# A change to a kernel

A Trainium2 kernel in raw Bass. Each change is traced through the code before it is run; then its result is given, and at the end why.

## The inputs

From the reference program:

~~~python
D_MODEL = 1024
BATCH = 1
SEQ = 256
DEPTH = 1
NSA_HEADS = 8
NSA_KV_GROUPS = 2
NSA_HPG = NSA_HEADS // NSA_KV_GROUPS
NSA_HEAD_DIM = 64
CMP_LEN = 32
CMP_STRIDE = 16
CMP_HIDDEN = 256
SEL_BLOCK = 64
SEL_TOP_N = 16
N_LOCAL_SEL = 2
WINDOW = 512
Q_BLOCK = 128
RET_HEADS = 4
RET_QK_DIM = 128
RET_V_DIM = 256
RET_CHUNK = 128
ROPE_BASE = 10000.0
REL_BUCKETS = 32
REL_MAX_DIST = 128
N_GROUPS = 4
EXPERTS_PER_GROUP = 8
N_EXPERTS = N_GROUPS * EXPERTS_PER_GROUP
EXPERT_TOP_K = 2
EXPERT_FF = 256
EPS = 1e-6
NSA_Q_W = NSA_HEADS * NSA_HEAD_DIM
NSA_KV_W = NSA_KV_GROUPS * NSA_HEAD_DIM
RET_QK_W = RET_HEADS * RET_QK_DIM
RET_V_W = RET_HEADS * RET_V_DIM
SPLITS = (NSA_Q_W, 6 * NSA_KV_W, 3 * NSA_HEADS, RET_QK_W, RET_QK_W, RET_V_W, RET_V_W, D_MODEL, D_MODEL)
IN_PROJ_W = NSA_Q_W + 6 * NSA_KV_W + 3 * NSA_HEADS + 2 * RET_QK_W + 2 * RET_V_W + 2 * D_MODEL
kernel_name = 'hybrid_nsa_retention_hmoe_block'
_drawn_inputs = setup_inputs
def setup_inputs(seed: int = 0) -> dict:
    key = jax.random.key(seed)
    ks = jax.random.split(key, 24)
    f32 = jnp.float32
    def nrm(k, shape, scale):
        return jax.random.normal(k, shape, f32) * scale
    D = D_MODEL
    return {
        'x': nrm(ks[0], (BATCH, SEQ, D), 1.0),
        'rel_bias': nrm(ks[1], (REL_BUCKETS, NSA_HEADS), 0.5),
        'norm_mix': 1.0 + nrm(ks[2], (DEPTH, D), 0.01),
        'w_in': nrm(ks[3], (DEPTH, D, IN_PROJ_W), D ** -0.5),
        'cmp_pos_k': nrm(ks[4], (DEPTH, CMP_LEN, NSA_HEAD_DIM), 0.1),
        'cmp_k_w1': nrm(ks[5], (DEPTH, CMP_LEN * NSA_HEAD_DIM, CMP_HIDDEN), (CMP_LEN * NSA_HEAD_DIM) ** -0.5),
        'cmp_k_w2': nrm(ks[6], (DEPTH, CMP_HIDDEN, NSA_HEAD_DIM), CMP_HIDDEN ** -0.5),
        'cmp_pos_v': nrm(ks[7], (DEPTH, CMP_LEN, NSA_HEAD_DIM), 0.1),
        'cmp_v_w1': nrm(ks[8], (DEPTH, CMP_LEN * NSA_HEAD_DIM, CMP_HIDDEN), (CMP_LEN * NSA_HEAD_DIM) ** -0.5),
        'cmp_v_w2': nrm(ks[9], (DEPTH, CMP_HIDDEN, NSA_HEAD_DIM), CMP_HIDDEN ** -0.5),
        'ret_norm': 1.0 + nrm(ks[10], (DEPTH, RET_V_W), 0.01),
        'w_nsa_up': nrm(ks[11], (DEPTH, NSA_Q_W, D), NSA_Q_W ** -0.5),
        'w_ret_up': nrm(ks[12], (DEPTH, RET_V_W, D), RET_V_W ** -0.5),
        'w_out': nrm(ks[13], (DEPTH, D, D), D ** -0.5),
        'norm_ffn': 1.0 + nrm(ks[14], (DEPTH, D), 0.01),
        'w_router_group': nrm(ks[15], (DEPTH, D, N_GROUPS), D ** -0.5),
        'b_router_group': nrm(ks[16], (DEPTH, N_GROUPS), 0.01),
        'w_router_expert': nrm(ks[17], (DEPTH, D, N_EXPERTS), D ** -0.5),
        'b_router_expert': nrm(ks[18], (DEPTH, N_EXPERTS), 0.01),
        'moe_w_gate': nrm(ks[19], (DEPTH, N_EXPERTS, D, EXPERT_FF), D ** -0.5),
        'moe_w_up': nrm(ks[20], (DEPTH, N_EXPERTS, D, EXPERT_FF), D ** -0.5),
        'moe_w_down': nrm(ks[21], (DEPTH, N_EXPERTS, EXPERT_FF, D), EXPERT_FF ** -0.5),
        'norm_final': 1.0 + nrm(ks[22], (D,), 0.01),
    }
def setup_inputs(seed=0):
    import zlib
    import numpy as np
    out = dict(_drawn_inputs(seed))
    spreads = {}
    factors = {'norm_mix': 3.205,
     'cmp_pos_k': 23.311,
     'ret_norm': 37.26,
     'b_router_group': 40.152,
     'b_router_expert': 32.336,
     'norm_final': 180.055,
     'cmp_pos_v': 63.527,
     'norm_ffn': 8.0}
    for name, (base, spread) in spreads.items():
        noise = np.random.default_rng([zlib.crc32(name.encode()), seed]).standard_normal(out[name].shape)
        drawn = base * np.exp(spread * noise) if base else spread * noise
        out[name] = jnp.asarray(drawn.astype(out[name].dtype))
    for name, factor in factors.items():
        out[name] = (out[name] * factor).astype(out[name].dtype)
    return out
~~~

## The kernel

This version passes the check below. Parts that the changes do not touch are left out, as marked.

~~~python
from contextlib import ExitStack
import numpy as np
import concourse.bass as bass
from concourse import mybir
F32 = mybir.dt.float32
U32 = mybir.dt.uint32
ALU = mybir.AluOpType
ACT = mybir.ActivationFunctionType
AX = mybir.AxisListType.X
P = 128
D, S = 1024, 256
KT = D // P
TT = S // P
# ... lines 14 to 19 left out
RH, RQ, RV = 4, 128, 256
NG, EPG, NE, FF = 4, 8, 32, 256
EPS = 1e-6
C = 32
BE = P // C
NB = NE // BE
ROUNDS = S // C
# ... lines 27 to 29 left out
COLS = dict(q=0, kv=512, ga=1280, qr=1304, kr=1816, vr=2328, gr=3352, gate_a=4376, gate_r=5400)
# ... lines 31 to 41 left out
def shape_tables():
# ... lines 43 to 50 left out
    half = RQ // 2
    inv = (np.float32(10000.0) ** (-np.arange(half, dtype=np.float32) / np.float32(half))).astype(np.float32)
# ... lines 53 to 65 left out
    fold = np.tile(np.eye(C, dtype=np.float32), (P // C, 1))
    packed = np.concatenate([ident, mc, hm, io, rot, dec, tri, fold, io + np.float32(MEMBER)], 1)
    return dict(buckets=buckets, packed=np.ascontiguousarray(packed))
# ... lines 69 to 72 left out
C_ROT = C_IO + NE
# ... lines 74 to 76 left out
C_IOM = C_FOLD + C
C_END = C_IOM + C
# ... lines 79 to 89 left out
END_JOBS = [("urX", 3), ("urV", 4), ("urZ", 5), ("urW", 7), ("mT00", 2), ("mT01", 1), ("out0", 6), ("mT11", 0), ("out1", 5),
            ("mT10", 2), ("x2T00", 1), ("out2", 4), ("x2T01", 3), ("route0T", 2), ("route0", 0), ("out3", 1), ("x2T10", 2), ("out4", 3),
            ("pos0", 1), ("x2T11", 0), ("route1", 0), ("x2T12", 2), ("pos1", 2), ("counts", 2)]
PIECES = dict(out0=(0, 0, 512), out1=(0, 512, 1024), out2=(1, 0, 512), out3=(1, 512, 768), out4=(1, 768, 1024))
TURNED = dict(x2T00=("out0", 0, 4), x2T01=("out1", 4, 8), x2T10=("out2", 0, 4), x2T11=("out3", 4, 6), x2T12=("out4", 6, 8))
NTH = dict(vr=1, gr=2, ga=3, gb=4, un=5, ur=6)
BATCH_C = ["GU.c", "HT.c", "WT.c"]
# ... lines 97 to 103 stand in the diff
ROUND_N = [SEG_N["first"][b] + (NB - 1) * SEG_N["body"][b] + SEG_N["last"][b] for b in range(4)]
NBANK = 8
PLACE = {}
LAST_N = [0] * NBANK
_i = 0
for _job in JOBS:
    if isinstance(_job, tuple):
        _job, _b = _job
# ... lines 112 to 122 left out
DENSE = {b: (sum(list(BLOCK_COLS.values())[:i]), n) for i, (b, n) in enumerate(BLOCK_COLS.items())}
LAST_USE = dict(kv0="vs", kv1="vwg", q="qT1", qr="qr1", kr="kr1", w1k="hpk", w1v="hpv", vr0="vrW", vr1="vrW",
                gr0="grW", gr1="grW", ga0="gaW", ga1="gaW", gb0="gbW", gb1="gbW")
def build(nc, a, out):
    with ExitStack() as ctx:
        def sb(name, shape, dt=F32):
            return ctx.enter_context(nc.sbuf_tensor(name, shape, dt))
        def sem(name):
            return ctx.enter_context(nc.semaphore(name))
        bank = [ctx.enter_context(nc.psum_tensor(f"bank{i}", [P, 512], F32)) for i in range(NBANK)]
        full = [sem(f"full{i}") for i in range(NBANK)]
        emptied = [sem(f"emptied{i}") for i in range(NBANK)]
        def ps(job):
            return bank[PLACE[job][0]]
# ... lines 137 to 161 left out
        def early_small(rows, *shape):
# ... lines 163 to 166 left out
            return v.rearrange(f"p ({' '.join(names)}) -> p {' '.join(names)}", **dict(zip(names, shape)))
# ... lines 168 to 179 left out
        def small(*shape):
# ... lines 181 to 184 left out
            return v.rearrange(f"p ({' '.join(names)}) -> p {' '.join(names)}", **dict(zip(names, shape)))
# ... lines 186 to 210 left out
        late = sb("late", [P, 16])
# ... lines 212 to 223 left out
        nffn = cst[:, C_ROT:C_ROT + D]
# ... lines 225 to 230 left out
        fold = cst[:, C_FOLD:C_FOLD + C]
        iota = cst[:, C_IO:C_IO + NE]
        iota_member = cst[:, C_IOM:C_IOM + C]
# ... lines 234 to 254 left out
        o_sb = nsa[:, 1024:2048].rearrange("p (h n) -> p h n", h=2)
        m1 = cst[:, C_ROT + D:C_ROT + D + 512]
        hide = st[:, :].rearrange("p (f s) -> p f s", f=2)
        h2T = nsa[:, 0:1024].rearrange("p (k t) -> p k t", k=KT)
        xe = Tb[:, :].rearrange("p (t d) -> p t d", t=TT)
        final = pair_a[:, 0:2048].rearrange("p (t d) -> p t d", t=TT)
        squared = pair_a[:, 2048:4096].rearrange("p (t d) -> p t d", t=TT)
        xw = first_steps[:, :, 0:S]
        first_queries = first_steps[:, :, S:S + 512]
        x_squared = cst[:, C_ROT + D:C_ROT + D + 512]
# ... lines 265 to 275 left out
        s_brow, s_out, s_rep = sem("bias_rows_stored"), sem("out_stored"), sem("bias_table_repeated")
# ... lines 277 to 279 left out
        s_rs, s_rstd = sem("variance_ready"), sem("rstd_ready")
# ... lines 281 to 302 left out
        s_hch = sem("expert_vector_chain")
        s_P1, s_P6, s_P7 = sem("first_product"), sem("sixth_product"), sem("seventh_product")
        s_P1_kept, s_P6_read, s_P7_read = sem("first_product_kept"), sem("sixth_product_read"), sem("seventh_product_read")
        s_T1, s_T2, s_T3, s_T4 = (sem(f"weight_sum{i}") for i in range(1, 5))
        s_swished = sem("gate_quarter_swished")
        s_S, s_aS, s_rS = sem("h_sums"), sem("attention_sums"), sem("retention_sums")
        s_ga, s_gb = sem("attention_gate_tanh"), sem("retention_gate_tanh")
# ... lines 310 to 315 stand in the diff
                return pair_b[:, :]
            i = BLOCKS.index(block)
            return ring[:, (i % NSLOT) * SLOT:(i % NSLOT + 1) * SLOT]
        def loaded(block):
            if block == "out1":
                return s_out1, 16
            i = BLOCKS.index(block)
# ... lines 323 to 339 left out
        def weights_of(group):
            return dict(un=("upn",), ur=("upr0", "upr1")).get(group, (group + "0", group + "1"))
        def results(group):
# ... lines 343 to 345 left out
            return v[:, 0, 0:512], v[:, 0, 512:D], v[:, 1, 0:512], v[:, 1, 512:D]
# ... lines 347 to 352 left out
        GU = [b.rearrange("p (k j n) -> p k j n", k=2, j=BE)
              for b in (pair_a[:, :], slots[0], slots[1], slots[3], slots[2], pair_b[:, :], spare[:, :])]
        down_pairs = (pair_c[:, :], pair_d[:, :], nsa[:, 2048:6144], pair_e[:, :], pair_f[:, :])
        nf = cst[:, C_ROT:C_ROT + D]
        first_down = (nsa[:, 1024:2048], nf)
        extra_down = cst[:, C_ROT + D:C_ROT + 2 * D]
# ... lines 359 to 361 left out
        def down_home(i):
            return down_pairs[i // 2][:, i % 2 * 2 * D:(i % 2 + 1) * 2 * D]
        def down_half(i, h):
            return down_home(i)[:, h * D:(h + 1) * D]
# ... lines 366 to 381 left out
        def place(seg, job, r, b=0):
            i = SEG[seg].index(job)
            k = (i + SEG_BANK0[seg]) % 4
            base = LAST_N[k] + i // 4
            if seg != "first":
                base += SEG_N["first"][k]
            if seg == "last":
                base += (NB - 1) * SEG_N["body"][k]
            return k, r * ROUND_N[k] + b * SEG_N["body"][k] + base
        def step_full(*at):
            k, n = place(*at)
            return full[k], n + 1
        def step_out(*at):
            k, n = place(*at)
            return emptied[k], n + 1
        def piece_used(r, b, i):
            if i < PIECES_GU - 1:
                return s_used, (r * NB + b) * (PIECES_GU - 1) + i + 1
            return step_full("body", "GU.c", r, b)
# ... lines 401 to 404 left out
        def rounds(eng, body, name):
            left, ahead = body(0)
            more, over = f"{name}_more_rounds", f"{name}_rounds_over"
            eng.br_cond(left < 2, on_true=over, on_false=more).branch_hint(ahead)
            with nc.body(more, valid_engines=[eng.engine]):
                with eng.Fori(1, ROUNDS) as r:
                    with eng.If(r < left):
                        body(r)
# ... lines 413 to 415 left out
        def _(sp):
# ... lines 417 to 421 left out
            for i, ks in enumerate(FIRST):
# ... lines 423 to 425 left out
                w = slice(KT + ks[0] * (S + 512) if i else 0, KT + (ks[-1] + 1) * (S + 512))
# ... lines 427 to 440 left out
            def down_row(e, h=None):
# ... lines 442 to 445 left out
                at = e % 2 * 2 * D + (h or 0) * D
                return down_v[e // 2:e // 2 + 1].rearrange("e p n -> (e p) n")[:, at:at + (2 * D if h is None else D)]
            def first_gu(e):
                load_gu(e % NGU, e % BE, e - e % BE)
            def gu_half(e, k):
                w = slice(k * 2 * D, (k + 1) * 2 * D)
# ... lines 452 to 460 left out
            def round_dw(j, b):
# ... lines 462 to 466 left out
                first = j // 2
                row = down_v[first:NE // 2 - BE // 2 + first + 1][bass.ds(b * (BE // 2), 1)].rearrange("e p n -> (e p) n")
                sp.dma_start(down_home(j + BE), row[:, j % 2 * 2 * D:(j % 2 + 1) * 2 * D]).then_inc(s_dw_round[j], 16)
# ... lines 470 to 485 left out
            def vec(dst, src, s):
                sp.dma_start(dst, src.rearrange("(a n) -> a n", a=1).broadcast_to((P, D))).then_inc(s, 16)
# ... lines 488 to 531 left out
            def reload_dw(b):
                sp.wait_ge(*step_full("body", "O1.c", 0, b - 2))
# ... lines 534 to 542 left out
            def first_round():
# ... lines 544 to 548 left out
                for b in range(3, NB):
                    for j in range(BE - 1 if b == NB - 1 else BE):
                        reload_gu(b * BE + j)
                    if b == NB - 1:
                        e = NE - 1
                        sp.wait_ge(*piece_used(0, (e - NGU) // BE, (e - NGU) % BE))
                        home, source = GU[e % NGU].rearrange("p k j n -> p (k j n)"), expert(gate_up_v, BE - 1, NE - BE)
                        sp.dma_start(home[:, 0:2 * D], source[:, 0:2 * D]).then_inc(s_first_step, 16)
                        sp.dma_start(home[:, 2 * D:4 * D], source[:, 2 * D:4 * D]).then_inc(s_gu[e % NGU], 16)
                    reload_dw(b)
            def one_round(r):
                if isinstance(r, int):
# ... lines 561 to 566 stand in the diff
                    round_dw(j, 0)
                with sp.Fori(0, NB - 1) as b:
                    for j in range(BE):
                        sp.wait_ge(*piece_used(r, b, j))
                        load_gu(j, j, b * BE + BE)
                    sp.wait_ge(*step_full("body", "O1.c", r, b))
# ... lines 573 to 584 stand in the diff
            pool.memset(ones[:, :], 1.0).then_inc(s_ones, 1)
            pool.wait_ge(s_ms, 1)
            def rstd(n, col):
                pool.wait_ge(s_rs, n)
                pool.tensor_tensor(st[:, col + 32:col + 34], st[:, col:col + 2],
                                   late[:, 10:11].broadcast_to((P, 2)), ALU.pow).then_inc(s_rstd, 1)
            pool.memset(relb[:, :], 1.0).then_inc(s_relone, 1)
# ... lines 592 to 598 left out
            pool.tensor_tensor(route_fold, ident[:, ROUTE_ROWS[0]], ident[:, ROUTE_ROWS[1]], ALU.add).then_inc(s_fold, 1)
# ... lines 600 to 604 left out
            for i in range(2):
                for g in range(GROUPS):
                    win = X[:, i, g, :].rearrange("p (c u two) -> p u c two", u=8, two=2)
                    for hi in range(2):
                        ins = pool.tensor_tensor(Xb[:, i, 8 * hi:8 * hi + 8, g, 0:NCMP], win[:, :, hi:hi + NCMP, 0],
                                                 vecT[:, 24 + 16 * i + 8 * hi:32 + 16 * i + 8 * hi].unsqueeze(2).broadcast_to((P, 8, NCMP)), ALU.add)
# ... lines 611 to 619 left out
            link(pool.tensor_scalar(hid2[:, :], hid2[:, :], 0.044715, 1.0, ALU.mult, ALU.add))
            pool.tensor_tensor(hid2[:, :], hid2[:, :], hid[:, :], ALU.mult).then_inc(s_garg, 1)
            pool.wait_ge(s_th, 1)
            link(pool.tensor_scalar(hid2[:, :], hid2[:, :], 1.0, 1.0, ALU.mult, ALU.add))
            link(pool.tensor_tensor(hid2[:, :], hid2[:, :], hid[:, :], ALU.mult))
            for n in range(2):
                for g in range(GROUPS):
                    c0 = 64 + n * 32 + g * 16
                    ins = pool.tensor_copy(hidv[:, n, g * 64:(g + 1) * 64].rearrange("p (h c) -> p h c", h=4),
                                           hid2[:, c0:c0 + 16].unsqueeze(1).broadcast_to((P, 4, 16)))
# ... lines 630 to 632 left out
            def weighted(piece):
                t, c0, c1 = PIECES[piece]
                pool.wait_ge(*piece_ready(piece))
                pool.tensor_tensor(xe[:, t, c0:c1], x[:, t, c0:c1], nffn[:, c0:c1], ALU.mult).then_inc(s_xr, 1)
            def router_rstd(t):
                pool.wait_ge(s_rs, 6 + t)
                pool.tensor_tensor(st[:, 36 + t:37 + t], st[:, 4 + t:5 + t], late[:, 10:11], ALU.pow).then_inc(s_rstd, 1)
            pool.wait_ge(s_nffn, 16)
            weighted("out0")
            weighted("out1")
            router_rstd(0)
            weighted("out2")
            weighted("out3")
            weighted("out4")
            router_rstd(1)
            for t in range(TT):
                pool.wait_ge(s_rs, 8 + t)
                pool.tensor_tensor(late[:, 2 + t:3 + t], late[:, t:t + 1], late[:, 10:11], ALU.pow).then_inc(s_rstd, 1)
        @block.tensor
        def _(pe):
            def begin(job):
# ... lines 654 to 656 left out
                return bank[b]
# ... lines 658 to 662 left out
            def mm(o, l, r, s, e):
                return nc.tensor.matmul(o, l, r, start=s, stop=e)
            def features(job, block, c0s, n=512):
                o = begin(job)
                pe.wait_ge(*loaded(block))
                for i, c0 in enumerate(c0s):
                    for k in range(KT):
                        if job == "kvcT" and i == 0 and k % 2 == 0:
                            pe.wait_ge(s_h, k // 2 + 1)
                        ins = mm(o[:, i * S:(i + 1) * S], cols(block, n)[:, k, c0:c0 + P], hT[:, k, :], k == 0, k == KT - 1)
                done(job, ins)
            def tokens(job, block, ts, c0, w, n=512, h=hT):
                o = begin(job)
                pe.wait_ge(*loaded(block))
                for i, t in enumerate(ts):
                    for k in range(KT):
                        ins = mm(o[:, i * w:(i + 1) * w], h[:, k, t * P:(t + 1) * P], cols(block, n)[:, k, c0:c0 + w],
                                 k == 0, k == KT - 1)
                done(job, ins)
            def product(o, l, r, first=True, last=True, ks=None):
                n = l.shape[1]
                for k in ks or range(n):
                    ins = nc.tensor.matmul(o, l[:, k, :], r[:, k, :], start=first and k == 0, stop=last and k == n - 1, skip_group_check=True)
                return ins
            def transposes(job, srcs):
                o = begin(job)
                for i, s in enumerate(srcs):
                    ins = nc.tensor.transpose(o[:, i * P:(i + 1) * P], s, ident)
                done(job, ins)
            def scores(t, pr):
# ... lines 693 to 695 left out
                for b in range(2):
                    for i in range(2):
                        rows = slice(i * HD, (i + 1) * HD)
                        ins = mm(os[i][:, b * S:b * S + w], qT[rows, pr, t * P:(t + 1) * P],
# ... lines 700 to 1058 left out
            o2 = begin("out2")
# ... lines 1060 to 1067 left out
            o3 = begin("out3")
# ... lines 1069 to 1072 left out
            o4 = begin("out4")
# ... lines 1074 to 1084 left out
            def add(q, l, r, s, e, w=512):
                return nc.tensor.matmul(bank[4 + q][:, 0:w], l, r, start=s, stop=e, skip_group_check=True)
            def steps(seg, r, b, weights):
                def start(job):
                    k, n = place(seg, job, r, b)
                    pe.wait_ge(emptied[k], n)
                    return bank[k]
                def end(job, ins):
                    ins.then_inc(full[place(seg, job, r, b)[0]], 1)
                def out(job):
                    pe.wait_ge(*step_out(seg, job, r, b))
# ... lines 1096 to 1101 left out
                def gather_part(n, t, h, o):
                    ins = gather_steps(t, o, 4 * h, 4 * h + 4)
                    if t == 1:
                        ins.then_inc(full[place("body", f"G{h}.n", 0)[0]], 1)
                def gather(n):
                    g0 = start("G0.n")
# ... lines 1108 to 1111 left out
                    f0 = start("F0.n")
                    gather_steps(0, f0, 0, 2)
                    if isinstance(r, int):
                        g1 = start("G1.n")
# ... lines 1116 to 1120 left out
                    end("F0.n", gather_steps(1, f0, 0, 2))
                    end("G0.n", gather_steps(1, g0, 2, 4))
                    if not isinstance(r, int):
                        out("F0.n")
                        gather_rest(n)
                def gather_rest(n):
                    o = bank[place("first", "G1.n", r)[0]]
                    if not isinstance(r, int):
                        start("G1.n")
# ... lines 1130 to 1136 left out
                def weight_transposes(n):
# ... lines 1138 to 1141 left out
                    end(f"WT.c", ins)
                def gate_up():
                    o = start("GU.c")
                    for i in range(PIECES_GU):
                        w, _, wait, _ = weights[i]
                        halved = seg == "last" and isinstance(r, int) and i == PIECES_GU - 1
                        if not halved:
                            pe.wait_ge(*wait)
                        first = seg == "body" and isinstance(b, int) and b == 0
                        if first and i == 0:
                            pe.wait_ge(*step_out("first", "F0.n", r))
                        elif first and i == 1:
                            pe.wait_ge(*step_out("first", "G0.n", r))
                        elif i % 2 == 0:
                            if first:
                                gather_rest(n)
                                counts()
                            pe.wait_ge(*step_out("body", f"G{i // 2}.n", r, (NB - 1 if seg == "last" else b) - 1))
                        for k in range(2):
                            if halved:
                                pe.wait_ge(*(wait if k else (s_first_step, 16)))
                            for j in range(BE):
                                ins = mm(o[j * C:(j + 1) * C, :], hg[:, 2 * i + k, j * C:(j + 1) * C], w[:, k, j, :],
                                         i == 0 and k == 0, i == PIECES_GU - 1 and k == 1)
                            if first and i == 0 and k == 0:
# ... lines 1167 to 1169 left out
                    end("GU.c", ins)
                def turn_hidden():
# ... lines 1172 to 1175 left out
                    end("HT.c", ins)
                def down(h):
                    o = start(f"O{h}.c")
                    for j in range(BE):
                        pe.wait_ge(*weights[j][3][h])
                    for f in range(2):
                        for j in range(BE):
                            ins = mm(o[j * C:(j + 1) * C, :], hide[:, f, j * C:(j + 1) * C],
                                     weights[j][1][h][:, f, :], f == 0, f == 1)
                    end(f"O{h}.c", ins)
                def combine(h):
                    out(f"O{h}.c")
                    for t in range(TT):
                        ins = add(2 * t + h, selWT[:, t * P:(t + 1) * P], o_sb[:, h, :], False, False)
                n = r * NB + (NB - 1 if seg == "last" else b)
                if seg == "first":
                    gather(n)
                    return
                if seg == "last":
                    pe.wait_ge(s_nf, 16)
                    for h in range(2):
                        o = start(f"NF{h}.c")
                        end(f"NF{h}.c", mm(o[:, :], ones[0:1, :], nf[0:1, h * 512:(h + 1) * 512], True, True))
                gate_up()
                if seg == "body":
                    gather_half(n + 1, 0)
                turn_hidden()
                if seg == "body":
                    gather_half(n + 1, 1)
                weight_transposes(n)
                out("HT.c")
                if seg == "body":
                    down(0)
                    down(1)
                    out("WT.c")
# ... lines 1211 to 1231 stand in the diff
                    down_piece(q, 0, o)
                    down_piece(q, 1, o)
# ... lines 1234 to 1248 stand in the diff
                    for j in range(BE):
                        if isinstance(r, int):
                            e = b * BE + j
                            i = e % NGU
                            gu = e // NGU + 1 + extra_loads(i, e >= NGU)
                            downs, waits = zip(*[down_of(e, h) for h in range(2)])
                        else:
# ... lines 1256 to 1260 left out
                steps("first", r, 0, None)
                if isinstance(r, int):
                    for b in range(NB - 1):
                        steps("body", r, b, weights(b))
                    left = rounds_left(pe)
                    steps("last", r, 0, weights(NB - 1))
                    return left
                with pe.Fori(0, NB - 1) as b:
                    steps("body", r, b, weights(b))
                steps("last", r, 0, weights(NB - 1))
            rounds(pe, one_round, "tensor")
        @block.scalar
        def _(act):
# ... lines 1274 to 1278 left out
            def copy(job, dst, src, scale=1.0):
                freed(job, nc.scalar.activation(dst, src, ACT.Copy, scale=scale))
# ... lines 1281 to 1302 left out
            nc.scalar.activation(sg[:, :, :], vwin[:, :, P:P + 24], ACT.Tanh, scale=0.5).then_inc(s_sg, 1)
            act.wait_ge(s_ms, 2)
            for i, nm in enumerate(("cmp_k_w2", "cmp_v_w2")):
# ... lines 1306 to 1313 left out
            def exps(h):
                act.wait_ge(s_neg, h + 1)
                for t in range(TT):
                    for b in range(2):
                        p = prob[:, h % 4, b, t * P:(2 * t + 1) * P] if t == 0 else prob[:, h % 4, b, P:384]
                        ins = nc.scalar.activation(p, p, ACT.Exp, bias=mneg[:, t, h, b:b + 1],
                                                   accum_out=sums[:, t, h, b:b + 1])
# ... lines 1321 to 1327 left out
            def swish(t, n):
# ... lines 1329 to 1334 left out
                nc.scalar.activation(dst, src, ACT.Tanh, scale=0.5).then_inc(s_gt, 1)
# ... lines 1336 to 1357 left out
            nc.scalar.activation(hid2[:, :], hid2[:, :], ACT.Tanh, scale=0.7978845608028654).then_inc(s_th, 1)
# ... lines 1359 to 1362 left out
            for g in range(GROUPS):
                for r in range(2):
                    nc.scalar.activation(Kc[r * HD:(r + 1) * HD, g, r, :], o[r * HD:(r + 1) * HD, g * 16:(g + 1) * 16],
                                         ACT.Copy, scale=0.5).then_inc(s_ac, 1)
# ... lines 1367 to 1391 left out
            def gate_tanh(group, q):
                dst = {"ga": gate_a, "gb": gate_b}[group][:, q // 2, q % 2 * 512:q % 2 * 512 + 512]
                s = {"ga": s_ga, "gb": s_gb}[group]
                if q == 0:
                    ins = nc.scalar.activation(dst, take(f"{group}X")[:, :], ACT.Tanh, scale=0.5)
# ... lines 1397 to 1401 left out
                nc.scalar.activation(dst, results(group)[q], ACT.Tanh, scale=0.5).then_inc(s, 1)
# ... lines 1403 to 1426 left out
            def squares(i, piece):
                t, c0, c1 = PIECES[piece]
                act.wait_ge(*piece_ready(piece))
                if i > 0:
                    act.wait_ge(s_sq, i)
                nc.scalar.activation(x_squared[:, 0:c1 - c0], x[:, t, c0:c1], ACT.Square, scale=D ** -0.5,
                                     accum_out=st[:, 204 + i:205 + i]).then_inc(s_sq, 1)
# ... lines 1434 to 1440 left out
            def normed(t):
                act.wait_ge(s_rstd, 6 + t)
                act.wait_ge(s_xr, (2, 5)[t])
                nc.scalar.activation(xe[:, t, :], xe[:, t, :], ACT.Copy, scale=st[:, 36 + t:37 + t]).then_inc(s_xn, 1)
            def seed(q):
                act.wait_ge(*is_emptied(("out2", "out1", "out0", "urW")[q]))
                for piece, (t, c0, c1) in PIECES.items():
                    if (t, c0 // 512) == divmod(q, 2):
                        act.wait_ge(*piece_ready(piece))
                nc.scalar.activation(bank[4 + q][:, :], x[:, q // 2, (q % 2) * 512:(q % 2 + 1) * 512], ACT.Copy).then_inc(s_seed, 1)
            def exps_router(t):
                act.wait_ge(s_rm, 2 * t + 1)
                nc.scalar.activation(rt[:, t, 108:109], rt[:, t, 48:49], ACT.Copy, scale=-1.0).then_inc(s_ra, 1)
                act.wait_ge(s_ra, 2 * t + 1)
                nc.scalar.activation(rt[:, t, 110:114], rt[:, t, 40:44], ACT.Exp, bias=rt[:, t, 108:109],
                                     accum_out=rt[:, t, 109:110]).then_inc(s_re, 1)
                act.wait_ge(s_rm, 2 * t + 2)
                nc.scalar.activation(rt[:, t, 115:116], rt[:, t, 96:97], ACT.Copy, scale=-1.0).then_inc(s_ra, 1)
                act.wait_ge(s_ra, 2 * t + 2)
                nc.scalar.activation(rt[:, t, 106:107], rt[:, t, 97:98], ACT.Exp, bias=rt[:, t, 115:116]).then_inc(s_re, 1)
            squares(0, "out0")
            turned("x2T00")
            squares(1, "out1")
# ... lines 1464 to 1469 left out
            squares(2, "out2")
# ... lines 1471 to 1473 left out
            squares(3, "out3")
            turned("x2T11")
            exps_router(0)
            squares(4, "out4")
# ... lines 1478 to 1481 left out
            def steps(seg, r, b):
                def out_of(job, dst, src=slice(0, 512)):
                    k, _ = place(seg, job, r, b)
                    act.wait_ge(*step_full(seg, job, r, b))
                    nc.scalar.activation(dst, bank[k][:, src], ACT.Copy).then_inc(emptied[k], 1)
                def gathered():
                    out_of("G0.n", hg[:, 0:4, :].rearrange("p k s -> p (k s)"))
                def tanh():
                    act.wait_ge(*step_full(seg, "GU.c", r, b))
                    nc.scalar.activation(hid_e, bank[place(seg, "GU.c", r, b)[0]][:, 0:FF], ACT.Tanh, scale=0.5).then_inc(s_tanh, 1)
                if seg == "first":
                    out_of("F0.n", hg[:, 0:2, :].rearrange("p k s -> p (k s)"), slice(0, 2 * P))
                    return
                if seg == "body" and isinstance(b, int) and b == NB - 2:
                    act.wait_ge(*step_full("body", "O0.c", 0, NB - 3))
                    act.dma_start(nf[0:1, :], a["norm_final"].rearrange("(a n) -> a n", a=1)).then_inc(s_nf, 16)
                if seg == "last":
                    for h in range(2):
                        out_of(f"NF{h}.c", nf[:, h * 512:(h + 1) * 512])
                tanh()
                if seg == "body":
                    gathered()
                out_of("HT.c", hide.rearrange("p f s -> p (f s)"), slice(0, 2 * P))
                out_of("WT.c", selWT[:, :], slice(0, S))
                if seg == "body":
                    out_of("O0.c", o_sb[:, 0, :])
            def one_round(r):
                steps("first", r, 0)
                if isinstance(r, int):
                    for b in range(NB - 1):
                        steps("body", r, b)
                    left = rounds_left(act)
                    steps("last", r, 0)
                    return left
# ... lines 1516 to 1528 stand in the diff
                nc.scalar.activation(final[:, t, 0:512], final[:, t, 0:512], ACT.Copy, scale=late[:, 2 + t:3 + t]).then_inc(s_fq, 1)
            act.wait_ge(s_fq, TT)
            act.dma_start(out[0, P:2 * P, 0:512], final[:, 1, 0:512]).then_inc(s_out, 16)
        @block.vector
        def _(dve):
            chain = [0]
# ... lines 1535 to 1552 left out
            for t in range(TT):
                dve.wait_ge(s_x[t], 16)
                ins = V.tensor_tensor_reduce(gr[:, t, :], x[:, t, :], x[:, t, :], 1.0, 0.0, ALU.mult, ALU.add,
                                             st[:, 200 + t:201 + t])
            link(ins)
            tsc(st[:, 0:2], st[:, 200:202], 1.0 / D, EPS, ALU.mult, ALU.add).then_inc(s_rs, 1)
# ... lines 1559 to 1569 left out
            def rotate(nm, s, i, turns):
# ... lines 1571 to 1576 left out
                lo, hi = slice(0, 64), slice(64, P)
# ... lines 1578 to 1580 left out
                V.tensor_tensor(q, q, tmp, ALU.add).then_inc(s_rot, 1)
# ... lines 1582 to 1600 left out
            def left_sums(v, s, sums):
                a11, a12, a21, a22 = left(v)
                V.tensor_tensor(s[0], a21, a22, ALU.add).then_inc(sums, 1)
# ... lines 1604 to 1634 left out
            def fifth_product(group):
# ... lines 1636 to 1638 left out
                freed(f"{group}Z", V.tensor_tensor(c22, o[:, :], c21, ALU.add))
                o = take(f"{group}V")
                dve.wait_ge(*is_emptied(f"{group}Z"))
                freed(f"{group}V", V.tensor_tensor(c12, o[:, :], c22, ALU.add))
            def sixth_product(group):
# ... lines 1644 to 1646 left out
                V.tensor_tensor(c12, ps(f"{group}W")[:, :], c12, ALU.add).then_inc(s_P6_read, 1)
            def seventh_product(group):
                c22 = results(group)[3]
                dve.wait_ge(s_P7, NTH[group])
                V.tensor_tensor(c22, ps(f"{group}W")[:, :], c22, ALU.add).then_inc(s_P7_read, 1)
# ... lines 1652 to 1741 left out
            def swish(t, n):
# ... lines 1743 to 1748 left out
                else:
                    V.scalar_tensor_tensor(g, g, 1.0, y[:, t, n * 512:(n + 1) * 512], ALU.add, ALU.mult).then_inc(s_swished, 1)
# ... lines 1751 to 1772 left out
            def retained(t, hp):
# ... lines 1774 to 1781 left out
                tsc(st[:, 8 + 4 * i:10 + 4 * i], st[:, 120:124].rearrange("p (a b) -> p b a", b=2)[:, 1, :], EPS, None,
                    ALU.add, ALU.bypass).then_inc(s_rs, 1)
# ... lines 1784 to 1845 left out
            def merge(t, n):
                w = slice(n * 512, n * 512 + 512)
                V.tensor_tensor(gate_a[:, t, w], gate_a[:, t, w], gate_b[:, t, w], ALU.add).then_inc(s_mrg, 1)
# ... lines 1849 to 1883 left out
            def residual(piece):
                t, c0, c1 = PIECES[piece]
# ... lines 1886 to 1889 left out
            def partial_variance():
                dve.wait_ge(s_sq, 4)
                link(V.scalar_tensor_tensor(st[:, 200:201], st[:, 206:207], EPS, st[:, 207:208], ALU.add, ALU.add))
            def variance(t):
                dve.wait_ge(s_sq, (2, 5)[t])
                if t == 0:
                    ins = V.scalar_tensor_tensor(st[:, 4:5], st[:, 204:205], EPS, st[:, 205:206], ALU.add, ALU.add)
                else:
                    ins = V.tensor_tensor(st[:, 5:6], st[:, 200:201], st[:, 208:209], ALU.add)
                ins.then_inc(s_rs, 1)
            def places(t):
                o = take(f"pos{t}")
                V.tensor_tensor(selG[:, t, :, :], iota_member.unsqueeze(1).broadcast_to((P, BE, C)),
                                o[:, 0:BE].unsqueeze(2).broadcast_to((P, BE, C)), ALU.is_equal).then_inc(s_sel, 1)
                freed(f"pos{t}", tsc(posm[:, t, :], o[:, 0:NE], -MEMBER, None, ALU.add, ALU.bypass))
                dve.wait_ge(*is_emptied(f"pos{t}"))
            def batch_cols(v, t, c):
                return v[:, t, bass.ds(c * BE, BE)].unsqueeze(2).broadcast_to((P, BE, C))
            def chosen(m, t, c):
                V.tensor_tensor(selG[:, t, :, :], iota[:, 0:C].unsqueeze(1).broadcast_to((P, BE, C)),
                                batch_cols(posm, t, c), ALU.is_equal).then_inc(s_sel, 1)
            def router(t):
# ... lines 1912 to 1915 left out
                freed(f"route{t}", V.scalar_tensor_tensor(rt[:, t, 8:44], o[:, 0:NE + NG], st[:, 36 + t:37 + t], rbias[:, :], ALU.mult, ALU.add))
# ... lines 1917 to 1921 left out
                link(V.scalar_tensor_tensor(masked, rt[:, t, 60:64].unsqueeze(2).broadcast_to((P, NG, EPG)), NEG, le, ALU.mult, ALU.add))
# ... lines 1923 to 1928 left out
                V.tensor_tensor(comb1[:, t, :], onehot[:, t, 0, :], onehot[:, t, 1, :], ALU.add).then_inc(s_member, 1)
# ... lines 1930 to 1943 left out
            def count_rounds():
# ... lines 1945 to 1947 left out
                link(tsc(nround[:, 8:16], iota[:, 0:ROUNDS], -float(C), nround[:, 0:1], ALU.mult, ALU.add))
                link(tsc(nround[:, 8:16], nround[:, 8:16], 0.0, None, ALU.is_gt, ALU.bypass))
                link(V.tensor_reduce(nround[:, 1:2], nround[:, 8:16], AX, ALU.add))
                V.tensor_copy(nround_i[:, :], nround[:, 1:2]).then_inc(s_nr, 1)
            def routing_weights():
                dve.wait_ge(s_re, 4)
                link(tsc(rt[:, :, 107:108], rt[:, :, 106:107], 1.0, None, ALU.add, ALU.bypass))
# ... lines 1955 to 1961 left out
                for t in range(TT):
                    ins = V.scalar_tensor_tensor(comb[:, t, :], onehot[:, t, 1, :], rt[:, t, 121:122], comb[:, t, :], ALU.mult, ALU.add)
                link(ins)
            def steps(seg, r, b):
                n = r * NB + b
                def out_of(job, dst, src=slice(0, 512)):
                    k, _ = place(seg, job, r, b if seg == "body" else 0)
                    dve.wait_ge(*step_full(seg, job, r, b if seg == "body" else 0))
                    V.tensor_copy(dst, bank[k][:, src]).then_inc(emptied[k], 1)
                def gathered():
                    out_of("G1.n", hg[:, 4:8, :].rearrange("p k s -> p (k s)"))
                def hidden():
                    dve.wait_ge(s_tanh, n + 1)
                    k, _ = place(seg, "GU.c", r, b if seg == "body" else 0)
                    V.scalar_tensor_tensor(hid_e, hid_e, 1.0, bank[k][:, 0:FF], ALU.add, ALU.mult).then_inc(s_hch, 1)
                    dve.wait_ge(s_hch, n + 1)
                    V.tensor_tensor(hid_e, hid_e, bank[k][:, FF:2 * FF], ALU.mult).then_inc(emptied[k], 1)
# ... lines 1979 to 1986 left out
                if seg == "first":
                    if not isinstance(r, int):
                        V.tensor_scalar(posm[:, :, :], posm[:, :, :], -float(C), None, ALU.add, ALU.bypass).then_inc(s_shift, 1)
# ... lines 1990 to 1992 left out
                    out_of("G0.n", hg[:, 2:4, :].rearrange("p k s -> p (k s)"), slice(0, 2 * P))
# ... lines 1994 to 2000 left out
                if seg == "body":
                    dve.wait_ge(s_w, n + 1)
                    select(b + 1)
                hidden()
                if seg == "body":
                    gathered()
                    dve.wait_ge(*step_full(seg, "WT.c", r, b))
                    select_weights(n + 1, b + 1)
                    out_of("O1.c", o_sb[:, 1, :])
# ... lines 2010 to 2017 stand in the diff
                    for b in range(NB - 1):
                        steps("body", r, b)
                    left = rounds_left(dve)
                    steps("last", r, NB - 1)
                    return left
# ... lines 2023 to 2046 stand in the diff
def expert_rows(gate, up, down):
    def by_row(w):
        return w[0].reshape(NB, BE, KT // 2, 2, P, FF).transpose(0, 2, 4, 3, 1, 5)
    gate_up = np.stack([by_row(gate), by_row(up)], 5).reshape(NE, P, 2 * KT * FF)
    halves = down[0].reshape(NE, FF // P, P, 2, D // 2).transpose(0, 3, 2, 1, 4).reshape(NE, 2, P, D)
    last = down[0][NE - BE:].reshape(BE, FF // P, P, 2, 2, 256).transpose(4, 1, 3, 2, 0, 5)
    halves[NE - BE:] = last.reshape(BE, 2, P, D)
    pairs = halves.reshape(NE // 2, 2, 2, P, D).transpose(0, 3, 1, 2, 4).reshape(NE // 2, P, 4 * D)
    pairs[0] = np.concatenate([halves[0].reshape(-1), halves[1].transpose(1, 0, 2).reshape(-1)]).reshape(P, 4 * D)
    return dict(moe_gate_up=gate_up, moe_down=pairs)
def columns(x, w_qr, norm_mix, norm_ffn, ret_norm, pos_k, pos_v):
# ... lines 2058 to 2062 left out
    return dict(first_steps=steps, vec_cols=np.concatenate(rows, 0).T)
W_IN = dict(kv0=(512, 1024), kv1=(1024, 1304), q=(0, 512), qr=(1304, 1816), kr=(1816, 2328), vr0=(2328, 2840), vr1=(2840, 3352),
            gr0=(3352, 3864), gr1=(3864, 4376), ga0=(4376, 4888), ga1=(4888, 5400), gb0=(5400, 5912), gb1=(5912, 6424))
def dense_rows(w_in, w1k, w1v, nsa_up, ret_up, w_out):
    whole = dict(w1k=(w1k, 0, 16), w1v=(w1v, 0, 16), upn=(nsa_up, 0, 4), upr0=(ret_up, 0, 4), upr1=(ret_up, 4, 8))
    made = []
    for b in DENSE:
        if b in W_IN:
            w, k0, k1, c0, c1 = w_in, 0, KT, *W_IN[b]
        elif b in ("out0", "out1"):
            c0 = 512 * int(b[3])
            w, k0, k1, c1 = w_out, 0, KT, c0 + 512
        else:
            w, k0, k1 = whole[b]
            c0, c1 = 0, w.shape[2]
        if b == "out1":
            made.append(w[0][:, c0:c1].reshape(KT, P, 2, 256).transpose(1, 2, 0, 3).reshape(P, -1))
            continue
        made.append(w[0][k0 * P:k1 * P, c0:c1].reshape(k1 - k0, P, c1 - c0).transpose(1, 0, 2).reshape(P, -1))
    return dict(dense=np.concatenate(made, 1))
def kernel(**inputs):
# ... lines 2084 to 2089 left out
    w_qr = inputs["w_in"][0][:, slice(*W_IN["qr"])]
    tables.update(columns(inputs["x"], w_qr, *(inputs[n] for n in ("norm_mix", "norm_ffn", "ret_norm", "cmp_pos_k", "cmp_pos_v"))))
# ... lines 2092 to 2096 left out
    out = nc.dram_tensor("out_0", (1, S, D), F32, kind="ExternalOutput").ap()
# ... lines 2098 to 2100 left out
~~~

## The check

Each version is built for the chip and then run in the instruction-level simulator with its race detector on. The run must end, and the outputs must be finite and agree with the reference within bounds. A version can fail by a data race, a semaphore race, a deadlock, NaN or inf, wrong values, a read of memory that it has not written, or a refusal by the build. The simulator fills memory that was never written with NaN and refuses most reads of bytes that still belong to an earlier tile. The race detector takes semaphore waits and drains, with what follows from them, as order. Queue order serves between TensorE's matmuls and transposes, except in the row-tile case below; on another engine it does not order a compute instruction's write after an earlier compute instruction's read, whatever the distance. It also counts as data races, when nothing orders them, two engines on one PSUM bank and 32-partition quadrant, reads included; two matmuls from different row tiles of one tiling mode into one bank and quadrant; and two Pool instructions in which different Q7 cores both read or both write the same 16 partitions, the cores being counted from each operand's start partition. A wait on an engine's compute instruction covers its earlier compute instructions. Most reads of SBUF or PSUM bytes last written under another tensor's name are refused, padding included.

## Change 1, to the kernel above

~~~diff
--- before.py
+++ after.py
@@ -97,7 +97,8 @@
 PIECES_GU = KT // 2
 ROUTE_ROWS = (slice(0, NG + NE), slice(64, 64 + NG + NE))
 FINAL_C = ["NF0.c", "NF1.c"]
-SUMMED = ((0, 0), (1, 0), (0, 1), (1, 1))
+SUMMED = [(t, half, columns, part) for half, columns, part in ((0, slice(0, 512), 4), (1, slice(0, 256), 6), (1, slice(256, 512), 11))
+          for t in range(2)]
 SEG = dict(first=["G0.n", "F0.n", "G1.n"], body=BATCH_C + ["G0.n", "O0.c", "G1.n", "O1.c"], last=FINAL_C + BATCH_C + [f"O{q}.c" for q in range(4)])
 SEG_BANK0 = dict(first=len(BATCH_C) % 4, body=0, last=0)
 SEG_N = {s: [sum((i + SEG_BANK0[s]) % 4 == b for i in range(len(js))) for b in range(4)] for s, js in SEG.items()}
@@ -310,6 +311,7 @@
         s_member = sem("members_added")
         s_half_used = sem("first_step_of_first_piece_used")
         s_M, s_seed, s_sum, s_fsq = sem("membership_ready"), sem("sums_seeded"), sem("sums_complete"), sem("final_squares")
+        s_part, s_piece, s_pcopy = sem("mean_squares_but_last_piece"), sem("last_down_first_columns"), sem("last_down_first_columns_copied")
         s_xnf, s_fin, s_fq = sem("final_weighted"), sem("right_half_ready"), sem("left_half_ready")
         def slot(block):
             if block == "out1":
@@ -561,6 +563,7 @@
                     first_round()
                     return rounds_left(sp)
                 sp.wait_ge(*step_full("last", "O3.c", r - 1))
+                sp.wait_ge(s_xnf, r * TT)
                 for j in range(BE):
                     load_gu(j, j, 0)
                 for j in range(BE):
@@ -573,12 +576,15 @@
                     for j in range(BE):
                         round_dw(j, b + 1)
             rounds(sp, one_round, "sync")
+            sp.wait_ge(s_fin, 1)
+            sp.dma_start(out[0, 0:P, 512:768], final[:, 0, 512:768]).then_inc(s_out, 16)
             sp.wait_ge(s_fq, 1)
             sp.dma_start(out[0, 0:P, 0:512], final[:, 0, 0:512]).then_inc(s_out, 16)
-            for t in range(TT):
-                sp.wait_ge(s_fin, t + 1)
-                sp.dma_start(out[0, t * P:(t + 1) * P, 512:D], final[:, t, 512:D]).then_inc(s_out, 16)
-            sp.wait_ge(s_out, 64)
+            sp.wait_ge(s_fin, 2)
+            sp.dma_start(out[0, 0:P, 768:D], final[:, 0, 768:D]).then_inc(s_out, 16)
+            sp.wait_ge(s_fin, 3)
+            sp.dma_start(out[0, P:2 * P, 512:D], final[:, 1, 512:D]).then_inc(s_out, 16)
+            sp.wait_ge(s_out, 80)
         @block.gpsimd
         def _(pool):
             pool.memset(late[:, 10:11], -0.5).then_inc(s_ms, 1)
@@ -1211,21 +1217,22 @@
                     combine(0)
                     combine(1)
                     return
-                def final_sums(q, ts=range(TT)):
-                    w = slice(q % 2 * 256, q % 2 * 256 + 256)
-                    out(f"O{q}.c")
-                    for t in ts:
+                def final_sums(q, c0=0, c1=256):
+                    w = slice(q % 2 * 256 + c0, q % 2 * 256 + c1)
+                    for t in range(TT):
                         ins = nc.tensor.matmul(bank[4 + 2 * t + q // 2][:, w], selWT[:, t * P:(t + 1) * P], o_sb[:, q // 2, w],
                                                start=False, stop=True, skip_group_check=True)
-                        if q % 2:
+                        if q and c1 == 256:
                             ins.then_inc(s_sum, 1)
-                def down_piece(q, f, o):
+                def down_piece(q, f, o, c0=0, c1=256):
                     homes, waits = weights[2 * (q % 2) + f][1], weights[2 * (q % 2) + f][3]
                     pe.wait_ge(*waits[q // 2])
                     w = homes[q // 2].rearrange("p k n -> p (k n)").rearrange("p (j n) -> p j n", j=BE)
                     for j in range(BE):
-                        ins = mm(o[j * C:(j + 1) * C, 0:256], hide[:, f, j * C:(j + 1) * C], w[:, j, :], f == 0, f == 1)
-                    if f == 1:
+                        ins = mm(o[j * C:(j + 1) * C, c0:c1], hide[:, f, j * C:(j + 1) * C], w[:, j, c0:c1], f == 0, f == 1)
+                    if c1 < 256:
+                        ins.then_inc(s_piece, 1)
+                    elif f == 1:
                         end(f"O{q}.c", ins)
                 def down_quarter(q):
                     o = start(f"O{q}.c")
@@ -1234,15 +1241,23 @@
                 down_quarter(0)
                 down_quarter(1)
                 out("WT.c")
+                out("O0.c")
                 final_sums(0)
+                o2 = start("O2.c")
+                down_piece(2, 0, o2)
+                out("O1.c")
                 final_sums(1)
-                down_quarter(2)
+                down_piece(2, 1, o2)
                 o3 = start("O3.c")
                 down_piece(3, 0, o3)
-                final_sums(2, (0,))
-                down_piece(3, 1, o3)
-                final_sums(2, (1,))
-                final_sums(3)
+                out("O2.c")
+                final_sums(2)
+                down_piece(3, 1, o3, 0, 128)
+                down_piece(3, 1, o3, 128, 256)
+                pe.wait_ge(s_pcopy, r + 1)
+                final_sums(3, 0, 128)
+                out("O3.c")
+                final_sums(3, 128, 256)
             def one_round(r):
                 def weights(b):
                     ws = []
@@ -1516,13 +1531,13 @@
                 with act.Fori(0, NB - 1) as b:
                     steps("body", r, b)
                 steps("last", r, 0)
-                act.wait_ge(s_sum, r * 4 + 4)
+                act.wait_ge(s_sum, r * 6 + 6)
                 nc.scalar.activation(late[:, 9:10], ident[:, 0:1], ACT.Copy)
             rounds(act, one_round, "scalar")
-            for i, (t, h) in enumerate(SUMMED):
+            for i, (t, h, w, part) in enumerate(SUMMED):
                 act.wait_ge(s_sum, i + 1)
-                nc.scalar.activation(squared[:, t, h * 512:(h + 1) * 512], bank[4 + 2 * t + h][:, :], ACT.Square, scale=D ** -0.5,
-                                     accum_out=late[:, 4 + 2 * t + h:5 + 2 * t + h]).then_inc(s_fsq, 1)
+                nc.scalar.activation(squared[:, t, h * 512 + w.start:h * 512 + w.stop], bank[4 + 2 * t + h][:, w], ACT.Square, scale=D ** -0.5,
+                                     accum_out=late[:, part + t:part + t + 1]).then_inc(s_fsq, 1)
             for t in range(TT):
                 act.wait_ge(s_xnf, t + 1)
                 act.wait_ge(s_rstd, 8 + t)
@@ -2010,8 +2025,14 @@
                 else:
                     for h in range(2):
                         dve.wait_ge(*step_out(seg, f"NF{h}.c", r, 0))
-                    for q in range(4):
+                    for q in range(3):
                         out_of(f"O{q}.c", o_sb[:, q // 2, q % 2 * 256:q % 2 * 256 + 256], slice(0, 256))
+                    for t in range(TT):
+                        dve.wait_ge(s_sum, r * 6 + t + 1)
+                        V.tensor_tensor(final[:, t, 0:512], bank[4 + 2 * t][:, :], nf[:, 0:512], ALU.mult).then_inc(s_xnf, 1)
+                    dve.wait_ge(s_piece, r + 1)
+                    V.tensor_copy(o_sb[:, 1, 256:384], bank[place(seg, "O3.c", r, 0)[0]][:, 0:128]).then_inc(s_pcopy, 1)
+                    out_of("O3.c", o_sb[:, 1, 384:512], slice(128, 256))
             def one_round(r):
                 steps("first", r, 0)
                 if isinstance(r, int):
@@ -2023,24 +2044,18 @@
                 with dve.Fori(0, NB - 1) as b:
                     steps("body", r, b)
                 steps("last", r, NB - 1)
-                dve.wait_ge(s_sum, r * 4 + 4)
+                dve.wait_ge(s_sum, r * 6 + 6)
                 V.memset(late[:, 8:9], 0.0)
             rounds(dve, one_round, "vector")
-            def weighted(t, h):
-                w = slice(h * 512, (h + 1) * 512)
-                return V.tensor_tensor(final[:, t, w], bank[4 + 2 * t + h][:, :], nf[:, w], ALU.mult)
-            def mean_square(t):
-                V.scalar_tensor_tensor(late[:, t:t + 1], late[:, 4 + 2 * t:5 + 2 * t], EPS, late[:, 5 + 2 * t:6 + 2 * t],
-                                       ALU.add, ALU.add).then_inc(s_rs, 1)
+            dve.wait_ge(s_fsq, 4)
+            V.scalar_tensor_tensor(late[:, 13:15], late[:, 4:6], EPS, late[:, 6:8], ALU.add, ALU.add).then_inc(s_part, 1)
+            dve.wait_ge(s_part, 1)
             for t in range(TT):
-                dve.wait_ge(s_fsq, t + 1)
-                weighted(t, 0).then_inc(s_xnf, 1)
-            for t in range(TT):
-                dve.wait_ge(s_fsq, 3 + t)
-                mean_square(t)
-            for t in range(TT):
+                dve.wait_ge(s_fsq, 5 + t)
+                V.tensor_tensor(late[:, t:t + 1], late[:, 13 + t:14 + t], late[:, 11 + t:12 + t], ALU.add).then_inc(s_rs, 1)
+            for t, c0, c1 in ((0, 512, 768), (0, 768, D), (1, 512, D)):
                 dve.wait_ge(s_rstd, 8 + t)
-                V.scalar_tensor_tensor(final[:, t, 512:D], bank[5 + 2 * t][:, :], late[:, 2 + t:3 + t], nf[:, 512:D],
+                V.scalar_tensor_tensor(final[:, t, c0:c1], bank[5 + 2 * t][:, c0 - 512:c1 - 512], late[:, 2 + t:3 + t], nf[:, c0:c1],
                                        ALU.mult, ALU.mult).then_inc(s_fin, 1)
 _INS = ["x", "rel_bias", "cmp_k_w2", "cmp_v_w2", "norm_ffn", "w_router_group", "b_router_group",
         "w_router_expert", "b_router_expert", "norm_final"]
~~~

### Trace

1. The hunks, in order.
- `SUMMED` becomes six entries (t, half, columns, part): left halves to `late` columns 4-5, right columns 0:256 to 6-7, right columns 256:512 to 11-12.
- New semaphores `s_part`, `s_piece`, `s_pcopy`.
- Sync, later rounds: an added wait `s_xnf >= r * TT` before the loads into `pair_a` (GU[0]).
- Sync, end: five output DMAs in all, `s_out` 80.
- PE, last segment: `final_sums` and `down_piece` take column ranges; O3's second step is split at column 128. Banks 0-7, `o_sb`, `s_sum`.
- ACT: squares over six pieces; the round-end wait becomes `r * 6 + 6`.
- DVE, last segment: weighted left halves from banks 4 and 6 into `final`, then O3 copied in two parts.
- DVE, end: partial mean squares in `late[:, 13:15]`, right halves in three pieces.

2. Banks of the last segment. `SEG["last"]` is NF0, NF1, GU, HT, WT, O0, O1, O2, O3 with `SEG_BANK0` 0. The index modulo 4 gives NF0 bank 0, NF1 bank 1, GU bank 2, HT bank 3, WT bank 0, O0 bank 1, O1 bank 2, O2 bank 3, O3 bank 0. The sums are in banks 4 + 2t + half: left halves in 4 and 6, right halves in 5 and 7.

3. Count of `s_sum`. The increment is under `if q and c1 == 256`. q=0 gives 0, q=1 gives 2 (t=0,1), q=2 gives 2, q=3 with (0,128) gives 0, q=3 with (128,256) gives 2. That is 6 a round, matching `r * 6 + 6` on ACT and DVE and `s_sum, r * 6 + t + 1` for the left halves. In round 0 the values 1 and 2 mean banks 4 and 6 are complete. The ACT squares i=0..5 wait for 1..6: left t0, left t1, right-first t0, t1, right-second t0, t1. The counts agree.

4. Does the PE order hang? PE: O0, O1 quarters; `out("WT.c")`, `out("O0.c")`, sums 0; O2 step 0; `out("O1.c")`, sums 1; O2 step 1; O3 step 0; `out("O2.c")`, sums 2; O3 step 1 columns 0:128 with `s_piece`; then columns 128:256 with full; then wait `s_pcopy`. DVE: copies O0, O1, O2, waits `s_sum` 1 and 2 (PE made them before `out("O2.c")`), then `s_piece`, then `s_pcopy`, then O3's full. Each wait is met by earlier PE work, so no cycle appears.

5. Weights per piece: `down_piece(3,1,o3,0,128)` and the second call read `w[:, j, c0:c1]`, the same 256 columns in two parts. Step 0 wrote all of 0:256 with start. The two calls with f=1 add to disjoint columns with `start=False`, so no bits are cleared and the values are right. `final_sums(3, 0, 128)` takes w = 256:384 and the second call 384:512; `o_sb[:, 1, 256:384]` comes from the `s_pcopy` copy and 384:512 from `out_of`. The arithmetic closes.

6. What orders the first O3 copy against the second O3 piece? PE issues:
`down_piece(3, 1, o3, 0, 128)` (last matmul increments `s_piece`)
`down_piece(3, 1, o3, 128, 256)`
`pe.wait_ge(s_pcopy, r + 1)`
DVE issues:
`dve.wait_ge(s_piece, r + 1)`
`V.tensor_copy(o_sb[:, 1, 256:384], bank[place(seg, "O3.c", r, 0)[0]][:, 0:128]).then_inc(s_pcopy, 1)`
In round 0, `s_piece` becomes 1 once the fourth 128-column matmul (j=3) ends. DVE may then read bank 0 on partitions 0:128. PE has no wait between that matmul and the next four, which write `o3[j*32:(j+1)*32, 128:256]`, bank 0 as well, in all four quadrants. `pe.wait_ge(*waits[q // 2])` in the second call is a weight load already waited for by the first. The PE wait for `s_pcopy` comes after these writes, and DVE's wait for O3's full comes after its read. Nothing orders the read against the writes.

7. Do disjoint columns save it? The Trainium skill's PSUM page says that TensorE writing and VectorE reading one bank and 32-partition quadrant collide even at disjoint columns, and that the guard is per bank × quadrant. The race rules of the check say the same. Each of the four writes shares its quadrant with the copy. This is a conflict in every round, round 0 included.

8. Other new bank sharing. In round 0, DVE waits `s_sum, 1` and reads `bank[4]` for `final`. If that round is the only one, ACT leaves `rounds` and, after `act.wait_ge(s_sum, 1)`, reads `bank[4]` for its square. The removed `dve.wait_ge(s_fsq, t + 1)` had ordered those two. Reads against reads in one bank count too. With more rounds, ACT's end-of-round wait for `r * 6 + 6` holds its squares past DVE's copies, since PE's last sums need O3 emptied, which DVE does after them. This one depends on the round count, which the data decides.

9. Similarly, for one round, ACT's square i=2 reads `bank[5][:, 0:256]` after `s_sum` 3 while PE's `final_sums(3, 0, 128)` writes `bank[5]` columns 256:384, held only by `s_pcopy`. No wait on `s_fsq` stands on PE. It is again a same-bank pair, conditional on the round count.

10. `final` is `pair_a[:, 0:2048]`, which GU[0] shares. The last batch's gate/up piece 28 uses GU[0] (28 % 7 = 0). DVE writes `final` after copying O0, whose full follows all GU matmuls on PE, so those reads are over. The next round's load into it waits `s_xnf, r * TT`, with TT=2 increments a round. That closes.

11. `nf[:, 0:512]` is written by ACT from NF0, and DVE waits `step_out(seg, "NF0.c")` first. `late` is 16 wide; columns 0-3 are variances and rstd, 4-7 and 11-12 parts, 8-9 scratch, 10 the exponent, 13-14 the partials: no overlap. `s_part` orders the write of 13:15 before its read. `s_fsq` 4, 5, 6 match the six squares.

12. Output: sync waits `s_fin` 1, `s_fq` 1, `s_fin` 2, `s_fin` 3, against DVE's three pieces in that order. Four sync DMAs plus ACT's one give 5 × 16 = 80. Closed.

13. Weighing: step 6 is certain on every run, since no edge exists in either direction; steps 8 and 9 add pairs of the same class for a single round. Values and counts are otherwise consistent, and no hang precedes it. The forecast is a data race on a PSUM bank: bank 0, with DVE's first O3 copy against PE's second O3 column piece, unless the bank 4 pair of step 8 is met earlier.

Verdict before the run: it fails with a data race (chance of passing: 3 in 100).

### Result

The version failed with a data race.

~~~text
PsumBankConflict: PSUM bank conflict (core 0): DVE READ(bank4) and the earlier Activation READ(bank4) both use PSUM bank 4, partitions 0-31, and nothing orders them: the earlier instruction is Activation instruction #182 and engine DVE is only synchronized with Activation instructions through #181.
Prior Instruction I-3053 : ACT Activation wait:S[sums_complete]>=1 out=[dt.float32@hT_and_y_set+2048:[[4096, 128], [1, 512]], dt.float32@late_set+4:[[16, 128], [1, 1]]] in=[dt.float32@bank4_set:[[512, 128], [1, 512]], 0, 0.03125, 0] func=ActivationFunctionType.Square  update:S[final_squares]++1
Current Instruction I-3873 : DVE TensorTensor wait:S[sums_complete]>=1 out=[dt.float32@hT_and_y_set:[[4096, 128], [1, 512]]] in=[dt.float32@bank4_set:[[512, 128], [1, 512]], dt.float32@cst_set+200:[[2252, 128], [1, 512]]] op=AluOpType.mult  update:S[final_weighted]++1
~~~

## Trying a fix

Step 8 found this pair: ACT's Square #182 and DVE's TensorTensor both read bank 4 after sums_complete >= 1, DVE synchronized only through #181. Bank 6 repeats it. Steps 6 and 9 name bank 0 and bank 5, mended too; waits supply the missing order.

~~~diff
--- before.py
+++ after.py
@@ -1254,6 +1254,6 @@
                 final_sums(2)
                 down_piece(3, 1, o3, 0, 128)
+                pe.wait_ge(s_pcopy, r + 1)
                 down_piece(3, 1, o3, 128, 256)
-                pe.wait_ge(s_pcopy, r + 1)
                 final_sums(3, 0, 128)
                 out("O3.c")
@@ -1536,5 +1536,7 @@
             rounds(act, one_round, "scalar")
             for i, (t, h, w, part) in enumerate(SUMMED):
-                act.wait_ge(s_sum, i + 1)
+                act.wait_ge(s_sum, i + 1 if i < TT else 5 + i % TT)
+                if i < TT:
+                    act.wait_ge(s_xnf, i + 1)
                 nc.scalar.activation(squared[:, t, h * 512 + w.start:h * 512 + w.stop], bank[4 + 2 * t + h][:, w], ACT.Square, scale=D ** -0.5,
                                      accum_out=late[:, part + t:part + t + 1]).then_inc(s_fsq, 1)
~~~

ACT squares banks 4 and 6 only after DVE's reads, and banks 5 and 7 only after their last sums, counts 5 and 6. PE writes O3's second piece after the first copy. DVE reaches that copy from earlier PE work, so no wait cycle arises; all increments are unchanged. The risk left is in omitted lines: other uses of late columns 11 to 14, or the simulator's view of an accumulation group finished in two column parts. Chance of passing: 80 in 100.

The patched version stopped with an error in the simulator.

~~~text
RuntimeError: I-2183: start=False matmul into bank0 outside an open accumulation group in that PSUM bank (none started, already stopped, or the data belongs to another group): missing start=True?
~~~

### A second try, on top of the first

The bank conflicts are no longer reported; a fault they hid now shows in change 1's split of O3. I-2183 is a start=False matmul into bank0 with no open group. Step 0 starts one group over columns 0:256. Step 1 on 0:128 passes f == 1 as its stop and closes it; the call on 128:256 then comes with start=False, very likely I-2183. Trace step 5 weighed only the written bits, not that stop. A repair can give each column range its own start and stop: both steps on 0:128, the copy, then both steps on 128:256. The second start clears bits, not data, and the first range is finished and copied by then. s_piece must rise only at f == 1, else DVE's r + 1 is met too early. O2 is never split, so it needs nothing.

~~~diff
--- before.py
+++ after.py
@@ -1231,5 +1231,5 @@
                     for j in range(BE):
                         ins = mm(o[j * C:(j + 1) * C, c0:c1], hide[:, f, j * C:(j + 1) * C], w[:, j, c0:c1], f == 0, f == 1)
-                    if c1 < 256:
+                    if f == 1 and c1 < 256:
                         ins.then_inc(s_piece, 1)
                     elif f == 1:
@@ -1250,9 +1250,10 @@
                 down_piece(2, 1, o2)
                 o3 = start("O3.c")
-                down_piece(3, 0, o3)
+                down_piece(3, 0, o3, 0, 128)
                 out("O2.c")
                 final_sums(2)
                 down_piece(3, 1, o3, 0, 128)
                 pe.wait_ge(s_pcopy, r + 1)
+                down_piece(3, 0, o3, 128, 256)
                 down_piece(3, 1, o3, 128, 256)
                 final_sums(3, 0, 128)
~~~

Each half of O3 is now a whole group of two matmuls per quadrant, the form that O0 to O2 already use. The first copy ends before the second start, so bank 0 has neither a conflict nor data lost. s_piece still rises once a round, as does O3's full count. The extra step 0 call repeats a weight wait already met. What remains is a fault later in the tail, which this run did not reach, perhaps in omitted uses of late. Chance of passing: 85 in 100.

The patched version passed the check.

The patch cures the bank 4 fault and gives each half of O3 a whole accumulation group; the passing run confirms the hunks together, on the simulator and not on a chip. The waits for banks 0, 5 and 7 were never tested alone. Given up are the overlap of O3's first copy with its second piece, the early squares of right columns 0:256, which now wait for `s_sum` 5 and 6, and the squares of the left halves before DVE's weighting, which they now follow.

## Why change 1 failed

The rule that decides the case is in the check and on the Trainium skill's PSUM page: two engines on one bank and quadrant conflict, reads included. PE's increment orders each read after the matmul, but not one read after the other. Before the change, `dve.wait_ge(s_fsq, t + 1)` stood before `weighted(t, 0)` and ordered them.

The second fault has a rule of its own: the simulator wants a `start=False` matmul without `skip_group_check=True` to fall in an open accumulation group of its bank. The message lists several possible reasons; that the stop passed on 0:128 ended the group which 128:256 still needed is inferred from the code and borne out by the patch that passed. Before the change both steps of O3 covered 0:256.

A chip would be exposed to the bank 4 pair too. The skill measured ScalarE-read against VectorE-read as PSUM_COLLISION on 20 of 20 executes, mostly with wrong data. Here harm needs the two reads to overlap. Whether they would is not known (not run): ACT may read at once after the increment, while DVE first has to copy O2, which PE completes after that increment. The stop is different: the same page measured that `last_mm` has no effect on trn2, so it alone would not change the sums.

The trace in hindsight. The forecast was right. Step 8 decided it: it names bank 4, `s_sum, 1` and the removed `s_fsq` wait, and that step holds. Step 13 put bank 0 first, with bank 4 as the exception. The message reports bank 4, whose read precedes the `s_pcopy` copy in DVE's code.

Step 5 looked at the written bits and the values of the split O3, but not at the stop that its first part passes. That gap hid the second refusal, which showed only once the bank 4 pair was ordered.

The first result settles only the bank 4 pair. The bank 0 pair of steps 6 and 7 and the bank 5 pair of step 9 were never reported, because waits for them went in with the first patch. The rules of the check cover both, and the patched version passed with them ordered.

To carry over. When a change moves a PSUM read earlier and swaps its wait on another reader's semaphore for one on the producer's, check that some wait still orders the two readers of that bank, and do the same for a bank split by columns between a writer and a reader. When the split cuts an accumulation, see that no part's stop closes a group which a later part still needs. Giving each part its own start and stop passed here, with the first part finished before the second start, since a start clears the written bits of the whole bank in its quadrants.
